# A change to a kernel

A Trainium2 kernel in raw Bass. Each change is traced through the code before it is run; then its result is given, and at the end why.

## The inputs

From the reference program:

~~~python
D_MODEL = 1024
BATCH = 1
SEQ = 2048
DEPTH = 1
DEC_BATCH = 1
DEC_SEQ = 32
PAST_LEN = 512
CHUNK = 64
WINDOW = 128
BAND_CHUNKS = WINDOW // CHUNK
CACHE_WIN = min(WINDOW, PAST_LEN)
HEAD_DIM = 64
N_Q_HEADS = 8
N_KV_HEADS = 2
GQA_GROUP = N_Q_HEADS // N_KV_HEADS
ATT_WIDTH = N_Q_HEADS * HEAD_DIM
KV_WIDTH = N_KV_HEADS * HEAD_DIM
ATT_SCALE = HEAD_DIM ** -0.5
RWKV_HEADS = 8
RWKV_HEAD = 64
RWKV_WIDTH = RWKV_HEADS * RWKV_HEAD
DECAY_LORA = 64
AAA_LORA = 64
GATE_LORA = 128
SHIFT_WIDTH = 3 * RWKV_WIDTH + DECAY_LORA + AAA_LORA + GATE_LORA
SHIFT_SPLITS = (RWKV_WIDTH, 2 * RWKV_WIDTH, 3 * RWKV_WIDTH,
                3 * RWKV_WIDTH + DECAY_LORA, 3 * RWKV_WIDTH + DECAY_LORA + AAA_LORA)
N_BRANCH = 2
GATE_WIDTH = N_BRANCH * D_MODEL
OFF_K = ATT_WIDTH
OFF_V = OFF_K + KV_WIDTH
OFF_RW = OFF_V + KV_WIDTH
OFF_GATE = OFF_RW + SHIFT_WIDTH
IN_WIDTH = OFF_GATE + GATE_WIDTH
D_FF = ((8 * D_MODEL + 3 * 256 - 1) // (3 * 256)) * 256
RMS_EPS = 1e-6
def setup_inputs(seed: int = 0) -> dict:
    key = jax.random.key(seed)
    ks = jax.random.split(key, 32)
    f32 = jnp.float32
    L = DEPTH
    nrm = lambda k, shape, scale: jax.random.normal(k, shape, f32) * scale
    return {
        'x_prompt': nrm(ks[0], (BATCH, SEQ, D_MODEL), 1.0),
        'x_sample': nrm(ks[1], (DEC_BATCH, DEC_SEQ, D_MODEL), 1.0),
        'cache_attn_k': nrm(ks[2], (L, DEC_BATCH, CACHE_WIN, N_KV_HEADS, HEAD_DIM), 1.0),
        'cache_attn_v': nrm(ks[3], (L, DEC_BATCH, CACHE_WIN, N_KV_HEADS, HEAD_DIM), 1.0),
        'state_rwkv': nrm(ks[4], (L, DEC_BATCH, RWKV_HEADS, RWKV_HEAD, RWKV_HEAD), 0.5),
        'state_shift': nrm(ks[5], (L, DEC_BATCH, 1, SHIFT_WIDTH), 1.0),
        'norm1_g': 1.0 + nrm(ks[6], (L, D_MODEL), 0.1),
        'w_in': nrm(ks[7], (L, D_MODEL, IN_WIDTH), D_MODEL ** -0.5),
        'attn_sinks': nrm(ks[8], (L, N_Q_HEADS), 1.0),
        'mu_shift': jax.random.uniform(ks[9], (L, SHIFT_WIDTH), f32),
        'w0': -1.0 + nrm(ks[10], (L, RWKV_WIDTH), 0.5),
        'w2': nrm(ks[11], (L, DECAY_LORA, RWKV_WIDTH), 0.5 * DECAY_LORA ** -0.5),
        'a0': nrm(ks[12], (L, RWKV_WIDTH), 0.1),
        'a2': nrm(ks[13], (L, AAA_LORA, RWKV_WIDTH), 0.5 * AAA_LORA ** -0.5),
        'g2': nrm(ks[14], (L, GATE_LORA, RWKV_WIDTH), GATE_LORA ** -0.5),
        'k_k': 1.0 + nrm(ks[15], (L, RWKV_WIDTH), 0.1),
        'k_a': 1.0 + nrm(ks[16], (L, RWKV_WIDTH), 0.1),
        'r_k': nrm(ks[17], (L, RWKV_HEADS, RWKV_HEAD), 0.1),
        'lnx_g': 1.0 + nrm(ks[18], (L, RWKV_WIDTH), 0.1),
        'lnx_b': nrm(ks[19], (L, RWKV_WIDTH), 0.02),
        'w_branch': nrm(ks[20], (L, N_BRANCH, ATT_WIDTH, D_MODEL), ATT_WIDTH ** -0.5),
        'w_out': nrm(ks[21], (L, D_MODEL, D_MODEL), D_MODEL ** -0.5),
        'norm2_g': 1.0 + nrm(ks[22], (L, D_MODEL), 0.1),
        'w_ffn_gate': nrm(ks[23], (L, D_MODEL, D_FF), D_MODEL ** -0.5),
        'w_ffn_up': nrm(ks[24], (L, D_MODEL, D_FF), D_MODEL ** -0.5),
        'w_ffn_down': nrm(ks[25], (L, D_FF, D_MODEL), D_FF ** -0.5),
        'final_norm_g': 1.0 + nrm(ks[26], (D_MODEL,), 0.1),
    }
def setup_inputs(seed=0):
    import zlib
    import numpy as np
    out = dict(_drawn_inputs(seed))
    spreads = {}
    factors = {'attn_sinks': 8.0, 'lnx_b': 8.0}
    for name, (base, spread) in spreads.items():
        noise = np.random.default_rng([zlib.crc32(name.encode()), seed]).standard_normal(out[name].shape)
        drawn = base * np.exp(spread * noise) if base else spread * noise
        out[name] = __import__('jax').numpy.asarray(drawn.astype(out[name].dtype))
    for name, factor in factors.items():
        out[name] = (out[name] * factor).astype(out[name].dtype)
    return out
~~~

## The kernel

This version passes the check below. Parts that the changes do not touch are left out, as marked.

~~~python
import itertools
from contextlib import ExitStack
import concourse.bass as bass
from concourse import mybir
F32 = mybir.dt.float32
F32R = mybir.dt.float32r
ALU = mybir.AluOpType
ACT = mybir.ActivationFunctionType
AX = mybir.AxisListType.X
D = 1024
CH = 64
NSAMP = 32
KD = D // 128
DFF = 2816
NFF = DFF // 128
GROUPS = (2, 4, 4, 4, 4, 4)
# ... lines 17 to 20 left out
NB = 4
# ... lines 22 to 28 left out
U_GA = NPL
U_BR = U_GA + KD
U_WO = U_BR + 2 * KD
# ... lines 32 to 45 left out
    return MT if b == NB - 1 else BT
def tokens(b):
    own = [(slice(0, BT), slice(CH + b * BT, CH + b * BT + BT))]
    return own + [(slice(BT, MT), slice(0, NSAMP))] if b == NB - 1 else own
def down_order(g, first):
    per = KD // g
    if not first:
        return [(d, k) for d in range(per) for k in range(g)]
    if g == 2:
        return [(0, 0), (1, 0), (2, 0), (0, 1), (1, 1), (2, 1), (3, 0), (3, 1)]
    return [(0, 0), (0, 1), (0, 2), (1, 0), (1, 1), (1, 2), (0, 3), (1, 3)]
def group_unit(s):
    return U_FF + sum(2 * g + KD for g in GROUPS[:s])
# ... lines 59 to 64 stand in the diff
        self.q = []
        self.h, self.cols = (2, HT) if width(b) > BT else (1, BT)
        self.half, self.spread = 0, self.h
    @property
    def last(self):
        return self.q[-1]
class Plan:
    def __init__(self):
        self.quanta, self.tiles, self.units, self.start, self.by = [], [], [], {}, {}
        self.slot, self.again, self.kept = [], [], {}
        for b in range(NB):
            self.begin("A", b)
            alone = NPL - 2 if b == 1 else NPL
            if b == 0:
                self.columns(("A", 0, 0, 0), ("A", 0, 1, 1))
            for i in range(2 if b == 0 else 0, alone):
                self.column("A", b, i, i)
            if alone < NPL:
                self.columns(("A", b, NPL - 2, NPL - 2), ("A", b, NPL - 1, NPL - 1))
            for g in GATES[b]:
                self.begin("G", g)
                at = [("G", g, i, U_GA + i if i < KD else U_BR + 2 * (i - KD)) for i in range(2 * KD)]
                self.columns(*at[:2])
                for c in at[2:-2]:
                    self.column(*c)
                self.columns(*at[-2:])
# ... lines 91 to 97 stand in the diff
            self.columns(("W", b, 0, U_WO), ("W", b, 1, U_WO + 1))
            for i in range(2, KD):
                self.column("W", b, i, U_WO + i)
        self.begin("late", 0)
# ... lines 102 to 114 stand in the diff
            self.piece[2 * (n // KD) + p // 4].append(n)
    def begin(self, stage, b):
        self.start[stage, b] = len(self.quanta)
    def tile(self, stage, b, i):
        t = Tile(stage, b, i, len(self.tiles))
        self.tiles.append(t)
        self.by[stage, b, i] = t
        return t
    def unit(self, source, parts):
        key = tuple(source)
        self.again.append(key in self.kept)
        if parts[0][0].stage in KEPT and key not in self.kept:
            self.kept[key] = len(self.kept)
        self.slot.append(self.kept.get(key))
        self.units.append(source)
        for t, p, k in parts:
            t.q.append(len(self.quanta))
            self.quanta.append((t, p, k))
    def column(self, stage, b, i, n):
        t = self.tile(stage, b, i)
        self.unit([(n, KD, 0)], [(t, k, k) for k in range(KD)])
    def columns(self, one, two):
        (a, na), (z, nz) = ((self.tile(*which), n) for *which, n in (one, two))
        for half in (0, 4):
            parts = [(t, p + k, half + k) for k in range(4) for t, p in ((a, 0), (z, 4))]
            self.unit([(na, 4, half), (nz, 4, half)], parts)
    def ffn(self, b, open_end):
        self.begin("F", b)
        for s, g in enumerate(GROUPS):
            for j in range(g):
                at = [(what, b, sum(GROUPS[:s]) + j, group_unit(s) + 2 * j + i) for i, what in enumerate(("Fg", "Fu"))]
                if s == j == 0:
                    self.columns(*at)
# ... lines 148 to 157 stand in the diff
        stage = "Fd" if half is None else f"Fd{half}"
        per = KD // g
        for first in range(0, KD, per):
            tiles = [self.tile(stage, b, s * KD + first + d) for d in range(per)]
            if half is not None:
                for t in tiles:
                    t.h, t.half = 1, half
            source = [(group_unit(s) + 2 * g + first + d, g, 0) for d in range(per)]
            self.unit(source, [(tiles[d], g * d + k, k) for d, k in down_order(g, first == 0)])
    def split(self, h):
        return 2 * self.fresh.index(h // 2) + h % 2
    def is_kept(self, h):
        return h >= 0 and not self.again[h // 2] and self.slot[h // 2] is not None
# ... lines 171 to 178 left out
def steps(engine, first, sample, final):
# ... lines 180 to 184 left out
    if engine == "V":
        s = ["ce1", "ce2"] * first + by("mx") + ["mx2"] + by("sub") + ["msk"] * (first or sample) + ["sk"]
        s += ["ksl", "n1", "zp"] + ["lwm"] * sample + ["scan", "sum", "den", "rec", "pn", "kt1", "kt2"] + ["ktm"] * sample
# ... lines 188 to 204 left out
    if engine == "A":
        s = ["ksq", "vt", "ksh", "z0", "z1", "z2", "z3", "a0", "a1", "a2", "a3", "ex", "es", "n2", "n3", "pm", "p", "ip"]
# ... lines 207 to 217 left out
class Pair:
    def __init__(self, g, b, before):
        self.g, self.b = g, b
        self.sample, self.first = g == NB * NPAIR, g == 0
# ... lines 222 to 228 left out
        self.base = {e: before.all(e) if before else 0 for e in ENGINES}
        self.before = before
# ... lines 231 to 248 left out
def pairs_of(plan):
    pairs = []
    for g in range(NB * NPAIR + 1):
        pairs.append(Pair(g, min(g // NPAIR, NB - 1), pairs[-1] if pairs else None))
    for b in range(NB):
# ... lines 254 to 258 left out
        for p, after in zip(own, own[1:] + [None]):
# ... lines 260 to 265 left out
        total = sum(w for w, _ in slots)
# ... lines 267 to 278 left out
def run(*streams):
    heads = []
    for i, s in enumerate(streams):
        for tag in s:
            heads.append([tag, i, s])
            break
    while heads:
        head = min(heads, key=lambda x: x[0:2])
# ... lines 287 to 298 left out
def hybrid_layer(nc, x, w, col, mats, loras, kv_cache, st_in, shift_in,
                 y, st_s, st_p, shift_s, shift_p, kv_s, kv_p):
    plan = Plan()
# ... lines 302 to 306 left out
    with ExitStack() as ctx:
# ... lines 308 to 402 left out
        dense = sem("dense_quanta")
# ... lines 404 to 425 left out
        def tile(stage, b, i):
            return plan.by[stage, b, i]
        def freed(t):
            e, n = plan.freed[t.n]
            return evac[e], n
        def bank(t):
            return plan.banks[t.n]
# ... lines 433 to 436 left out
        def sums(b, one):
            return PS[:, 6:8, 0:HT] if b == NB - 1 else PS[:, one, 0:BT]
        def view(ap, b):
            return ap.rearrange("p (h n) -> p h n", h=2) if b == NB - 1 else ap
        def loads(b):
            return 16 * sum(len(tokens(i)) for i in range(b + 1))
# ... lines 443 to 446 left out
        for h in range(2 * len(plan.units)):
            if plan.again[h // 2]:
                piece_loads[h] = 32 * (1 + sum(1 for g in piece_loads if g % 4 == h % 4))
            elif plan.is_kept(h):
                piece_stores[h] = 32 * (1 + sum(1 for g in piece_stores if g % 4 == h % 4))
# ... lines 452 to 462 left out
        SUMS = [("X", 1), ("N", 0), ("F", 0), ("N", 1), ("F", 1), ("N", 2), ("F", 2), ("F0", 3), ("F1", 3)]
        raw_out = [e1, acc]
        ring = [t[:] for t in (e1, acc, accn)] + [xin[:, 4 + i, :] for i in range(4)]
        def share(what, b):
            return slice(HT * int(what[1]), HT * int(what[1]) + HT) if what[1:] else slice(0, width(b))
        def final(what, b, k):
            return tile("Fd" + what[1:], b, (len(GROUPS) - 1) * KD + k)
# ... lines 470 to 492 left out
        def n2_tag(m, k, part):
            what, b = SUMS[m]
            if what == "X":
# ... lines 496 to 500 left out
            if what == "N":
# ... lines 502 to 507 left out
            if part in ("sq", "add"):
                return final(what, b, k).last + {"sq": 2.2, "add": 3.5}[part]
            end = final(what, b, KD - 1).last
            return end + {"ms": 4.9, "ln": 6.2, "ex": 7.4, "t": 10.0 + 3 * k}[part]
        @block.sync
        def _(sp):
# ... lines 514 to 533 left out
            def kept_again():
                for h in piece_loads:
# ... lines 536 to 538 left out
                    sp.wait_ge(dense, plan.piece[h - 4][-1] + 1)
# ... lines 540 to 544 left out
            def x_in():
                for b in range(1, NB):
                    for k in range(KD):
                        yield n2_tag(0, k, "ld") if b == 1 else n1_tag(b, k, "ld")
                        if k == 0 and b > 1:
                            sp.wait_ge(dense, Q["B", b - 1])
# ... lines 551 to 553 left out
            def x_res():
                for b in range(NB):
                    for k in range(KD):
# ... lines 557 to 559 left out
                        elif b < NB - 1:
                            yield n2_tag(mf(b - 1), k, "t") + 16.0
                            sp.wait_ge(y_st[k], 16 * b)
                        else:
                            yield Q["W", b] + 0.4 + 0.8 * k
                            if k == 0:
                                sp.wait_ge(dense, Q["W", b])
                        for own, there in tokens(b):
                            sp.dma_start(xres[b][:, k, own], x[:, k, there]).then_inc(xres_ld[k], 16)
            def gates_out():
                for b in range(NB):
                    for i in range(2 * KD):
                        t = tile("G", b, i)
                        yield t.last + 2.3
                        sp.wait_ge(*freed(t))
                        sp.dma_start(scr[b % 2][:, i, 0:width(b)], gst[:, i % 4, 0:width(b)]).then_inc(g_st[i % KD], 16)
            def gates_in():
                for b in range(NB):
                    T = width(b)
                    for d, k in itertools.product(range(KD), range(2)):
                        if d < 2:
                            yield Q["B", b] + 0.1 + 0.2 * d + 0.1 * k
                            if d == k == 0:
                                p = last_pair(b)
                                for s, e in ((V2, "V2"), (A2, "A2"), (G2, "G2"), (T2, "T2")):
# ... lines 585 to 591 stand in the diff
                        sp.dma_start(buf[:, k, 0:T], scr[b % 2][:, k * KD + d, 0:T]).then_inc(g_ld[d % 2][k], 16)
            def y_out():
                for b in range(NB - 1):
                    for k in range(KD):
                        yield n2_tag(mf(b), k, "t") + 1.0
                        sp.wait_ge(y_done, b * KD + k + 1)
                        for own, there in tokens(b):
                            sp.dma_start(y[:, k, there], xres[b][:, k, own]).then_inc(y_st[k], 16)
                first = CH + (NB - 1) * BT
                for f, cols in enumerate((((0, HT, first),), ((HT, BT, first + HT), (BT, MT, 0)))):
                    for k in range(KD):
                        yield n2_tag(len(SUMS) - 2 + f, k, "t") + 1.0
                        sp.wait_ge(y_done, (NB - 1 + f) * KD + k + 1)
                        for a, z, there in cols:
                            sp.dma_start(y[:, k, there:there + z - a], xlast[:, k, a:z]).then_inc(y_st[k], 16)
            def small():
# ... lines 608 to 625 left out
                sp.wait_ge(*freed(t))
# ... lines 627 to 643 left out
            sp.wait_ge(s_out, 16 * 6)
            for k in range(KD):
                sp.wait_ge(y_st[k], 16 * (NB - 1 + 3))
        @block.tensor
        def _(pe):
            def product():
                for n, (t, p, k) in enumerate(plan.quanta):
                    yield float(n)
                    piece, first = 2 * (n // KD) + p // 4, n == t.q[0]
                    if n == plan.piece[piece][0]:
                        if plan.again[piece // 2]:
                            pe.wait_ge(kept_ld[piece % 4], piece_loads[piece])
                        else:
# ... lines 657 to 667 stand in the diff
                        if t.stage == "A" and b == 0 and t.i < NRAW:
                            mv = (mh[0], ml[0])
                            if t.i == 0:
                                pe.wait_ge(raw_lo, k + 1)
                        elif t.stage == ("G" if b == 1 else "A") and t.i == (NRAW if b == 0 else 0):
                            pe.wait_ge(h_lo, KD * N1[b] + k + 1)
                    elif t.stage in ("Fg", "Fu"):
                        mv = (hh[b], hl[b])
                        if t.stage == "Fg" and t.i == 0:
                            pe.wait_ge(h_lo, KD * N2[b] + k + 1)
                    elif t.stage == "Ba":
                        mv = (ath, atl)
                        if t.i == 0 and first:
                            pe.wait_ge(V, last_pair(b).at("V", "atl"))
                    elif t.stage == "Br":
                        mv = (rwh, rwl)
                        if t.i == 0 and first:
                            pe.wait_ge(A2, last_pair(b).all("A2"))
                            pe.wait_ge(G2, last_pair(b).all("G2"))
                    elif t.stage == "W":
                        mv = (mh[b], ml[b])
                        if t.i == 0:
                            pe.wait_ge(m_lo, KD * b + k + 1)
# ... lines 691 to 696 stand in the diff
                    i = piece % 4
                    for a, (wt, mov) in enumerate(((wh[i], mv[0]), (wh[i], mv[1]), (wl[i], mv[0]))):
                        for f in range(t.h):
                            mm = pe.matmul(PS[:, bank(t) + f, 0:t.cols], wt[:, cols], mov[:, m, (t.half + f) * t.cols:(t.half + f + 1) * t.cols],
                                           start=(first and a == 0), stop=(n == t.last and a == 2))
                    mm.then_inc(dense, 1)
            def norm_sum(b, s, one):
                if b < NB - 1:
                    return pe.matmul(PS[:, one, 0:BT], mat[:, M_ONE], s[:, 0:BT], start=True, stop=True)
                for f in range(2):
                    mm = pe.matmul(PS[:, 6 + f, 0:HT], mat[:, M_ONE], s[:, f * HT:f * HT + HT], start=True, stop=True)
                return mm
            def norms1():
# ... lines 710 to 718 left out
            def norms2():
                for m, (what, b) in enumerate(SUMS):
# ... lines 721 to 723 left out
                    if what[0] == "F" and b >= NB - 2:
                        pe.wait_ge(n1_rs, 2 * len(USES))
                    if what[1:]:
                        pe.matmul(PS[:, 6 + int(what[1]), 0:HT], mat[:, M_ONE], accn[:, share(what, b)],
# ... lines 728 to 733 left out
            def tiles(c, src, dst, bank_, col_, lhs, rhs, j, w_=CH):
# ... lines 735 to 749 left out
            def fronts():
                for pr in pairs:
                    yield from front(pr)
            def tails():
                for pr in pairs:
                    yield from tail(pr)
            def front(pr):
                step = Order(pr, "T")
                W, n, b, prev = pr.w, pr.n, pr.b, pr.before
                def flat(t):
                    return t[:].rearrange("p a w -> p (a w)")[:, 0:4 * W]
                def xsl(plane, r=slice(0, 128), a=0, z=None):
                    return rw[r, plane, pr.c0 + a:pr.c0 + (W if z is None else z)]
# ... lines 763 to 767 left out
                pe.wait_ge(*freed(tile("A", b, NRW + 5)))
                if b == NB - 1:
                    pe.wait_ge(*freed(tile("G", b, 2 * KD - 1)))
# ... lines 771 to 782 left out
                def low_rank(bank_, r, m, plane, j):
                    return pe.matmul(PS[:, bank_, W * j:W * j + W], lora[r, m, 128 * j:128 * j + 128],
                                     xsl(plane, r), start=True, stop=True)
# ... lines 786 to 820 left out
                for j in range(4):
                    for c in pr.chs:
                        mm = tiles(c, own, home, 3 + c, 0, lambda r, j, par: ra[r, j * n + c, 1, :],
# ... lines 824 to 849 left out
                for j in range(4):
                    for c in pr.chs:
                        tiles(c, home, own, 5 + 2 * c, 0, of(yd[c]), of(xe[c]), j)
                for j in range(4):
                    for c in pr.chs:
                        mm = tiles(c, home, own, 5 + 2 * c, 256, of(xe[c]), of(yd[c]), j)
# ... lines 856 to 868 left out
                for j in range(4):
                    for c in pr.chs:
                        tiles(c, own, home, 4 + 2 * c, 0, part(xy[c], 1), part(xy[c], 0), j)
                for j in range(4):
                    for c in pr.chs:
                        tiles(c, own, home, 4 + 2 * c, 256, part(xy[c], 0), part(xy[c], 1), j)
                for j in range(4):
                    for c in pr.chs:
                        mm = tiles(c, own, home, 5 + 2 * c, 0, part(xy[c], 0), of(pts[c][0]), j)
# ... lines 878 to 884 left out
                for j in range(4):
                    for c in pr.chs:
                        tiles(c, home, own, 4 + 2 * c, 0, part(xy4[c], 1), part(xy4[c], 0), j)
                for j in range(4):
                    for c in pr.chs:
                        mm = tiles(c, home, own, 5 + 2 * c, 0, part(xy4[c], 0), of(pts[c][1]), j)
# ... lines 891 to 897 left out
                for j in range(4):
                    for c in pr.chs:
                        mm = tiles(c, own, home, 4 + 2 * c, 0, of(xd[c]), of(pts[c][2]), j)
# ... lines 901 to 903 left out
                for j in range(4):
                    for c in pr.chs:
                        mm = tiles(c, own, away, 3 + 2 * c, 0, lambda r, j, par: xsl(8 + j, r, CH * c, CH * c + CH),
# ... lines 907 to 913 left out
                for j in range(4):
                    for c in pr.chs:
                        mm = tiles(c, home, own, 4 + 2 * c, 0, of(pts[c][3]), lambda r, j, par: mat[r, M_ID, r], j)
# ... lines 917 to 924 left out
                for j in range(4):
                    for c in pr.chs:
                        mm = tiles(c, away, own, 4 + 2 * c, 0, lambda r, j, par: lm[c][r, par, j, CH:128],
# ... lines 928 to 931 left out
                for j in range(4):
                    for c in pr.chs:
                        tiles(c, own, home, 5 + 2 * c, 0, of(yd[c]), of(yo[c]), j)
                for j in range(4):
                    for c in pr.chs:
                        mm = tiles(c, own, home, 5 + 2 * c, 256, of(yo[c]), of(yd[c]), j)
# ... lines 938 to 944 left out
                for j in range(4):
                    for c in pr.chs:
                        tiles(c, home, own, 4 + 2 * c, 0, part(xy[c], 0), part(xy[c], 1), j)
                for j in range(4):
                    for c in pr.chs:
                        mm = tiles(c, home, own, 5 + 2 * c, 0, part(xy[c], 1), of(pts[c][3]), j)
# ... lines 951 to 962 left out
                elif prev:
# ... lines 964 to 966 left out
                for j in range(4):
                    first = tiles(0, own, home, 7, 0, lambda r, j, par: ra[r, j * n, 1, :], of(st), j, CV)
                    mm = tiles(0, own, away, 5, 0, lambda r, j, par: st[r, j, 0:CH], lambda r, j, par: ra[r, j * n, 0, :], j)
# ... lines 970 to 973 left out
                for j in range(4):
                    for c in pr.chs:
                        mm = tiles(c, own, home, 4 + 2 * c, 0, of(xd[c]), of(pts[c][4]), j)
# ... lines 977 to 986 left out
            def tail(pr):
                step = Order(pr, "T2")
                W, n, prev = pr.w, pr.n, pr.before
# ... lines 990 to 992 left out
                for c in pr.chs:
                    if c:
                        yield pr.t("Q1")
                        pe.wait_ge(V2, pr.at("V2", "oO0"))
                        for j in range(4):
                            first = tiles(c, own, home, b1_, 0, lambda r, j, par: ra[r, j * n + c, 1, :], of(st), j, CV)
                            mm = tiles(c, own, away, b0_, 0, lambda r, j, par: st[r, j, 0:CH], lambda r, j, par: ra[r, j * n + c, 0, :], j)
# ... lines 1000 to 1006 left out
                    for j in range(4):
                        mm = tiles(c, home, home, b1_, 0, of(pts[c][5]), of(rhs_[c]), j, CV)
# ... lines 1009 to 1032 left out
        def _(act):
# ... lines 1034 to 1042 left out
            def rounding():
                for h in (2 * u + i for u in plan.fresh for i in range(2)):
# ... lines 1045 to 1047 left out
                    if h >= 4:
                        act.wait_ge(dense, plan.piece[h - 4][-1] + 1)
# ... lines 1050 to 1053 left out
            def shifted():
                for b in range(NB):
                    for i in range(NRW):
                        t = tile("A", b, i)
                        yield max(t.last + 1.05, 20.5 + 1.4 * i) if b == 0 and i < NRAW else t.last + 1.05
                        act.wait_ge(dense, t.last + 1)
# ... lines 1060 to 1073 left out
                    act.wait_ge(*freed(tile("A", b, NRW - 1)))
# ... lines 1075 to 1079 left out
            def gate_tanh():
                for b in range(NB):
                    for i in range(2 * KD):
                        t = tile("G", b, i)
                        yield t.last + 1.05
                        act.wait_ge(dense, t.last + 1)
                        if i >= 4:
                            act.wait_ge(g_st[(i - 4) % KD], 32 * b + 16 * ((i - 4) // KD + 1))
                        elif b == 1:
# ... lines 1089 to 1091 left out
            def merged():
                for b in range(NB):
                    T = width(b)
                    for d in range(KD):
                        yield tile("Br", b, d).last + 3.2
                        act.wait_ge(m_sum, b * KD + d + 1)
                        act.activation(mh[b][:, d, 0:T], acc[:, 0:T], ACT.Copy).then_inc(m_hi, 1)
            def ffn():
                for b in range(NB):
                    T = width(b)
                    for j in range(NFF):
                        t = tile("Fg", b, j)
                        yield t.last + (2.2 if b == NB - 1 else 1.05)
                        act.wait_ge(dense, t.last + 1)
                        if j:
                            act.wait_ge(f_acc, b * NFF + j)
                        if j == 0:
                            act.wait_ge(h_lo, KD * (N2[b] + 1))
                        tanh_table()
                        if b == NB - 1:
                            act.wait_ge(f_s, j + 1)
                            act.activation(e2[:, 0:T], e1[:, 0:T], ACT.Tanh, scale=0.5).then_inc(f_t, 1)
                        else:
                            act.activation(view(e1[:, 0:T], b), psv(t), ACT.Tanh, scale=0.5).then_inc(f_t, 1)
                        yield tile("Fu", b, j).last + (3.4 if b == NB - 1 else 2.3)
                        act.wait_ge(f_acc, b * NFF + j + 1)
                        if j == 0:
# ... lines 1119 to 1124 stand in the diff
            def raw_first():
                for k in range(KD):
                    yield n1_tag(0, k, "rawhi")
                    act.wait_ge(xin_ld[k], loads(0))
                    act.activation(mh[0][:, k, :], xin[:, k, 0:BT], ACT.Copy, scale=cst[:, C_N1 + k:C_N1 + k + 1]).then_inc(raw_hi, 1)
            def norm1():
                for u, b in enumerate(USES):
                    bb = min(b, NB - 1)
                    T = width(bb)
                    for k in range(KD):
                        if b == NB:
                            yield n1_tag(b, k, "rawhi")
                            act.wait_ge(*freed(tile("W", bb, k)))
                            act.wait_ge(dense, free_h(True, b, k))
# ... lines 1139 to 1144 left out
                        else:
                            src = xlast[:, k, 0:T]
                            act.wait_ge(*freed(tile("W", bb, k)))
# ... lines 1148 to 1165 left out
                    for k in range(KD) if b < NB else ():
                        yield n1_tag(b, k, "hi")
                        act.wait_ge(h_t, KD * N1[b] + k + 1)
                        if b:
                            act.wait_ge(dense, free_h(True, b, k))
                        act.activation(hh[bb][:, k, 0:T], nt[k % 2][:, 0:T], ACT.Copy).then_inc(h_hi, 1)
            def norm2(which):
                sq = [acc, e1]
                for m in which:
                    what, b = SUMS[m]
                    own = share(what, b)
                    for k in range(KD):
                        yield n2_tag(m, k, "sq")
                        if what == "X":
                            act.wait_ge(xin_ld[k], loads(b))
                            if k == 0:
                                act.wait_ge(*freed(tile("A", 0, NRAW - 1)))
                        else:
                            act.wait_ge(*freed(tile("W", b, k) if what == "N" else final(what, b, k)))
                        if k == 0 and what == "N" and b == 0:
                            act.wait_ge(h_lo, KD * (N1[1] + 1))
                        if k == 0 and what[0] == "F":
                            act.wait_ge(h_lo, KD * (N2[b] + 1))
                        if k == 1 and what[0] == "F":
                            act.wait_ge(f_lo, NFF * (b + 1))
                        if k == 1 and what == "N":
# ... lines 1192 to 1198 left out
                    if what == "F":
                        act.wait_ge(h_t, KD * (N2[b] + 1))
                    done = sum(KD for w_, _ in SUMS[:m] if w_ == "F")
                    sum_ = PS[:, 6 + int(what[1]), 0:HT] if what[1:] else PS[:, 7, 0:BT]
# ... lines 1203 to 1209 left out
                    for k in range(KD) if what[0] != "F" else ():
                        yield n2_tag(m, k, "hi")
                        act.wait_ge(h_t, KD * (N1 if what == "X" else N2)[b] + k + 1)
                        act.wait_ge(dense, free_h(what == "X", b, k))
                        act.activation(hh[b][:, k, own], ring[k % 7][:, own], ACT.Copy).then_inc(h_hi, 1)
            def fronts():
                for pr in pairs:
                    yield from front(pr)
            def tails():
                for pr in pairs:
                    yield from tail(pr)
            def front(pr):
# ... lines 1222 to 1289 left out
                if pr.before:
                    act.wait_ge(G2, pr.before.all("G2"))
# ... lines 1292 to 1343 left out
        def _(pool):
# ... lines 1345 to 1356 left out
            def fronts():
                for pr in pairs:
                    yield from front(pr)
            def tails():
                for pr in pairs:
                    yield from tail(pr)
            def front(pr):
# ... lines 1364 to 1402 left out
                if pr.before:
                    pool.wait_ge(V2, pr.before.at("V2", "ob"))
# ... lines 1405 to 1418 left out
        def _(dve):
# ... lines 1420 to 1430 left out
                                                op0=ALU.mult, op1=ALU.add)
            def merged_rest():
                for b in range(NB):
                    T = width(b)
                    for d in range(KD):
                        yield tile("Br", b, d).last + 4.4
                        dve.wait_ge(m_hi, b * KD + d + 1)
                        dve.tensor_tensor(ml[b][:, d, 0:T], acc[:, 0:T], mh[b][:, d, 0:T], ALU.subtract).then_inc(m_lo, 1)
            def ffn_rest():
                for b in range(NB):
                    T = width(b)
                    for j in range(NFF):
                        newest = j + 1 in itertools.accumulate(GROUPS)
# ... lines 1444 to 1449 stand in the diff
                    bb = min(b, NB - 1)
                    T = width(bb)
                    for k in range(KD):
                        yield n1_tag(b, k, "lo")
                        dve.wait_ge(h_hi, KD * N1[b] + k + 1)
                        dve.tensor_tensor(hl[bb][:, k, 0:T], nt[k % 2][:, 0:T], hh[bb][:, k, 0:T], ALU.subtract).then_inc(h_lo, 1)
            def norm2_rest():
                for m, (what, b) in enumerate(SUMS):
                    T = width(b)
                    for k in range(KD) if what[0] != "F" else ():
                        yield n2_tag(m, k, "lo")
                        dve.wait_ge(h_hi, KD * (N1 if what == "X" else N2)[b] + k + 1)
                        dve.tensor_tensor(hl[b][:, k, 0:T], ring[k % 7][:, 0:T], hh[b][:, k, 0:T], ALU.subtract).then_inc(h_lo, 1)
            def projections():
                for b in range(NB):
                    for i in range(NRW):
                        t = tile("A", b, i)
                        if b == 0 and i < NRAW:
                            yield max(t.last + 1.05, 20.0 + 1.4 * i)
                            dve.wait_ge(dense, t.last + 1)
# ... lines 1470 to 1486 left out
                    if b:
                        yield t.last + 3.2
                        dve.wait_ge(lmu, b if b < NB - 1 else b + 1)
                        dve.wait_ge(*freed(t))
# ... lines 1491 to 1499 left out
                    for i in range(6):
                        t = tile("A", b, NRW + i)
                        yield t.last + 1.05
                        dve.wait_ge(dense, t.last + 1)
# ... lines 1504 to 1507 left out
                        if i == 4 and b:
                            dve.wait_ge(lead_kv, b)
                        if t.h == 1:
                            dve.tensor_copy(kvp[:, i - 4, CH:KS], psv(t)).then_inc(evac["V"], 1)
                        else:
                            dve.tensor_copy(kvp[:, i - 4, CH:CH + HT], PS[:, k, 0:HT])
                            dve.tensor_copy(kvp[:, i - 4, CH + HT:KS], PS[:, k + 1, 0:BT - HT])
                            dve.tensor_copy(kvp[:, i - 4, KS + CH:KS + CH + NSAMP],
                                            PS[:, k + 1, BT - HT:HT]).then_inc(evac["V"], 1)
            def merged():
                for b in range(NB):
                    T = width(b)
                    buf = gb3 if b == NB - 1 else gb
# ... lines 1521 to 1527 stand in the diff
                                dve.wait_ge(m_sum, b * KD + d)
                            if k == 0 and d == 0 and b == 0:
                                dve.wait_ge(h_lo, KD * (N1[1] + 1))
                            if k == 0 and d == 0 and b:
                                dve.wait_ge(n2_add, (KD - 1) * (mf(b - 1) + 1 if b < NB - 1 else mf(b - 1)))
                            dve.scalar_tensor_tensor(out=view(out[:, 0:T], b), in0=view(buf[d % 2][:, k, 0:T], b), scalar=1.0,
                                                     in1=psv(t), op0=ALU.add, op1=ALU.mult).then_inc(evac["V"], 1)
                        yield t.last + 2.2
                        dve.wait_ge(*freed(t))
                        if b or d:
                            dve.wait_ge(m_lo, b * KD + d)
                        if b and d == 0:
                            dve.wait_ge(f_lo, NFF * b)
                        dve.tensor_tensor(acc[:, 0:T], e1[:, 0:T], e2[:, 0:T], ALU.add).then_inc(m_sum, 1)
            def residual(t, b, k):
                if t.spread > t.h:
                    xr = xlast[:, k, HT * t.half:HT * t.half + HT]
                    dve.scalar_tensor_tensor(out=xr, in0=psv(t), scalar=0.5, in1=xr,
                                             op0=ALU.mult, op1=ALU.add).then_inc(evac["V"], 1)
                    return
                xr = xres[b][:, k, 0:width(b)]
                dve.scalar_tensor_tensor(out=view(xr, b), in0=psv(t), scalar=0.5, in1=view(xr, b),
                                         op0=ALU.mult, op1=ALU.add).then_inc(evac["V"], 1)
            def output():
                for b in range(NB):
                    for k in range(KD):
                        t = tile("W", b, k)
                        yield t.last + 1.05
                        dve.wait_ge(dense, t.last + 1)
                        dve.wait_ge(xres_ld[k], loads(b))
                        residual(t, b, k)
# ... lines 1559 to 1567 stand in the diff
                                continue
                            yield t.last + 2.4
                            dve.wait_ge(f_t, b * NFF + j + 1)
                            dve.scalar_tensor_tensor(out=view(e1[:, 0:T], b), in0=view(e1[:, 0:T], b), scalar=1.0, in1=psv(t),
                                                     op0=ALU.add, op1=ALU.mult).then_inc(evac["V"], 1)
                            u = tile("Fu", b, j)
                            yield max(u.last + 1.05, t.last + 2.5)
                            dve.wait_ge(dense, u.last + 1)
                            dve.wait_ge(*freed(t))
                            if b or j:
                                dve.wait_ge(f_lo, b * NFF + j)
# ... lines 1579 to 1593 stand in the diff
                yield t.last + 1.05
                dve.wait_ge(dense, t.last + 1)
                if j == 0:
                    dve.wait_ge(n1_rs, 2 * len(USES))
                else:
                    dve.wait_ge(f_acc, b * NFF + j)
                dve.tensor_tensor(view(e1[:, 0:T], b), psv(t), r, ALU.mult).then_inc(evac["V"], 1)
                dve.wait_ge(*freed(t))
                dve.sem_inc(f_s, 1)
                yield t.last + 3.4
                dve.wait_ge(f_t, b * NFF + j + 1)
                dve.scalar_tensor_tensor(out=e1[:, 0:T], in0=e2[:, 0:T], scalar=1.0, in1=e1[:, 0:T],
                                         op0=ALU.add, op1=ALU.mult).then_inc(f_v, 1)
                yield max(u.last + 1.05, t.last + 3.5)
                dve.wait_ge(dense, u.last + 1)
# ... lines 1609 to 1611 left out
                dve.wait_ge(*freed(u))
# ... lines 1613 to 1621 left out
            def norm1():
                for u, b in enumerate(USES):
                    T = width(min(b, NB - 1))
                    if b == NB:
                        yield from last_raw(b, u, T)
# ... lines 1627 to 1652 left out
            def norm2(which):
                sq = [acc, e1]
                for m in which:
                    what, b = SUMS[m]
                    own = share(what, b)
# ... lines 1658 to 1663 left out
                    for k in range(KD):
# ... lines 1665 to 1667 left out
                        if what[0] == "F":
                            scaled(xr, xr, C_NF, k, rs[:, own]).then_inc(y_done, 1)
                            continue
                        first, gain = (KD * N1[b], C_N1) if what == "X" else (KD * N2[b], C_N2)
# ... lines 1672 to 1674 left out
            def fronts():
                for pr in pairs:
                    yield from front(pr)
            def tails():
                for pr in pairs:
                    yield from tail(pr)
            def front(pr):
# ... lines 1682 to 1737 left out
                if pr.before:
                    dve.wait_ge(G, pr.before.at("G", "lb"))
# ... lines 1740 to 1755 left out
                step("sum")
                dve.tensor_reduce(m2_, heads(smn), AX, ALU.add).then_inc(V, 1)
                own("sum")
# ... lines 1759 to 1781 left out
                if pr.before:
                    dve.wait_ge(T2, pr.before.at("T2", f"o1{pr.before.chs[-1]}"))
# ... lines 1784 to 1812 left out
                if pr.before:
                    dve.wait_ge(V2, pr.before.at("V2", f"st2{pr.before.chs[-1]}"))
# ... lines 1815 to 1821 left out
                if pr.before:
                    dve.wait_ge(V2, pr.before.at("V2", "on"))
# ... lines 1824 to 1838 left out
                if pr.before:
                    dve.wait_ge(V2, pr.before.at("V2", "gate"))
# ... lines 1841 to 1852 left out
                def grow(name, st_, bank_, k, src, dst):
                    for c in pr.chs:
# ... lines 1855 to 1858 left out
                        for par, what in enumerate(("E", "O")):
                            r = dst(c, par)
                            tt_(f"{name}{what}{c}", pts[c][k][r], pts[c][k - 1][src(c, par)], q8(bank_ + 2, r), ALU.add)
# ... lines 1862 to 1890 left out
            def tail(pr):
# ... lines 1892 to 1919 left out
                for c in pr.chs:
# ... lines 1921 to 1935 left out
                    for what in (output, state) if c == pr.chs[-1] else (state, output):
                        what(c)
# ... lines 1938 to 1978 left out
def kernel(**inputs):
    import numpy as np
    import concourse.bacc as bacc
    from concourse.bass_utils import run_bass_kernel_spmd
# ... lines 1983 to 2002 left out
    first = 0
    for g in GROUPS:
# ... lines 2005 to 2007 left out
        for j in range(KD):
            part = np.zeros((D, 128), f32)
            part[0:128 * g] = a["w_ffn_down"][0][128 * first:128 * (first + g), 128 * j:128 * j + 128]
            units.append(part)
# ... lines 2012 to 2016 left out
    col = np.concatenate([cols(a[n][0]) for n in ("mu_shift", "w0", "a0", "k_k", "k_a")]
# ... lines 2018 to 2057 left out
~~~

## The check

Each version is built for the chip and then run in the instruction-level simulator with its race detector on. The run must end, and the outputs must be finite and agree with the reference within bounds. A version can fail by a data race, a semaphore race, a deadlock, NaN or inf, wrong values, a read of memory that it has not written, or a refusal by the build. The simulator fills memory that was never written with NaN and refuses most reads of bytes that still belong to an earlier tile.

## Change 1, to the kernel above

~~~diff
--- before.py
+++ after.py
@@ -59,6 +59,8 @@
 NU = group_unit(len(GROUPS))
 NRAW = 7
 KEPT = ("G", "Fg", "Fu", "Fd")
+def plane(s, k):
+    return k + 2 if s == 0 else k
 class Tile:
     def __init__(self, stage, b, i, n):
         self.stage, self.b, self.i, self.n = stage, b, i, n
@@ -91,7 +93,11 @@
             if b:
                 self.ffn(b - 1, b == NB - 1)
             self.begin("B", b)
-            for d in range(KD):
+            a0, a1, r0, r1 = (self.tile(what, b, d) for what in ("Ba", "Br") for d in range(2))
+            for one, two, side in ((a0, a1, 0), (r0, r1, 4)):
+                self.unit([(U_BR + 1, 4, side), (U_BR + 3, 4, side)],
+                          [(one, k, k) for k in range(4)] + [(two, 4 + k, k) for k in range(4)])
+            for d in range(2, KD):
                 a, r = self.tile("Ba", b, d), self.tile("Br", b, d)
                 self.unit([(U_BR + 2 * d + 1, KD, 0)], [(a, k, k) for k in range(4)] + [(r, 4 + k, k) for k in range(4)])
             self.begin("W", b)
@@ -102,13 +108,21 @@
         self.down(NB - 2, len(GROUPS) - 1)
         self.ffn(NB - 1, False)
         self.begin("end", 0)
-        self.freed, self.banks = [], []
+        self.freed, self.banks, self.held = [], [], []
+        holder, turn = {}, 0
         count = {"A": 0, "V": 0}
         for t in self.tiles:
             e = "A" if t.stage == "G" else "V"
             count[e] += 1
             self.freed.append((e, count[e]))
-            self.banks.append(2 * (t.n % 3) if t.spread == 2 else t.n % 3)
+            if t.n and self.tiles[t.n - 1].spread != t.spread:
+                turn = 2 if t.spread == 2 else min(range(3), key=lambda k: holder[k].n)
+            first = turn * t.spread
+            turn = (turn + 1) % 3
+            mine = range(first, first + t.spread)
+            self.banks.append(first)
+            self.held.append({holder[k].n for k in mine if k in holder})
+            holder.update({k: t for k in mine})
         self.fresh = [u for u, again in enumerate(self.again) if not again]
         self.piece = [[] for _ in range(2 * len(self.units))]
         for n, (_, p, _) in enumerate(self.quanta):
@@ -148,10 +162,12 @@
                 else:
                     for c in at:
                         self.column(*c)
+                if s == 1 and j == 0:
+                    self.down(b, 0)
             if b == NB - 1 and s == len(GROUPS) - 1:
                 for f in range(2):
                     self.down(b, s, f)
-            elif not (open_end and s == len(GROUPS) - 1):
+            elif s and not (open_end and s == len(GROUPS) - 1):
                 self.down(b, s)
     def down(self, b, s, half=None):
         g = GROUPS[s]
@@ -585,7 +601,7 @@
                                     sp.wait_ge(s, p.all(e))
                         else:
                             t = tile(("Ba", "Br")[k], b, d - 2)
-                            yield t.last + 2.0
+                            yield max(t.last, tile("Br", b, 0).last + 1.3 if d > 2 else 0) + 2.0
                             sp.wait_ge(*freed(t))
                         sp.wait_ge(g_st[d], 32 * (b + 1))
                         buf = (gb3 if b == NB - 1 else gb)[d % 2]
@@ -657,11 +673,8 @@
                             pe.wait_ge(hi_done, plan.split(piece) + 1)
                             pe.wait_ge(lo_done, plan.split(piece) + 1)
                     b = t.b
-                    if first and t.n >= 3:
-                        pe.wait_ge(*freed(plan.tiles[t.n - 3]))
-                        for before in plan.tiles[t.n - 2:t.n]:
-                            if before.spread != t.spread:
-                                pe.wait_ge(*freed(before))
+                    for before in sorted(plan.held[t.n]) if first else ():
+                        pe.wait_ge(*freed(plan.tiles[before]))
                     m = k
                     if t.stage in ("A", "G"):
                         mv = (hh[b], hl[b])
@@ -691,6 +704,7 @@
                     else:
                         mv = (fh[b], fl[b])
                         s = t.i // KD
+                        m = plane(s, k)
                         if t.stage != "Fd1" and n < tile(t.stage, b, s * KD).q[0] + KD:
                             pe.wait_ge(f_lo, NFF * b + sum(GROUPS[:s]) + k + 1)
                     cols = slice(128 * (p % 4), 128 * (p % 4) + 128)
@@ -1119,6 +1133,7 @@
                             for s in range(KD):
                                 act.wait_ge(g_st[s], 32 * (b + 1) if b == NB - 1 else 32 * (b + 2))
                         k = j - sum(g for i, g in enumerate(GROUPS) if sum(GROUPS[:i + 1]) <= j)
+                        k = plane(0 if j < GROUPS[0] else 1, k)
                         act.activation(fh[b][:, k, 0:T], acc[:, 0:T], ACT.Copy).then_inc(f_hi, 1)
                         if b == NB - 1 and j == NFF - 1:
                             log_table()
@@ -1444,6 +1459,7 @@
                         yield tile("Fu", b, j).last + (4.6 if b == NB - 1 else 2.35 if newest else 3.5)
                         dve.wait_ge(f_hi, b * NFF + j + 1)
                         k = j - sum(g for i, g in enumerate(GROUPS) if sum(GROUPS[:i + 1]) <= j)
+                        k = plane(0 if j < GROUPS[0] else 1, k)
                         dve.tensor_tensor(fl[b][:, k, 0:T], acc[:, 0:T], fh[b][:, k, 0:T], ALU.subtract).then_inc(f_lo, 1)
             def norm1_rest():
                 for b in USES[:-1]:
@@ -1521,7 +1537,7 @@
                     for d in range(KD):
                         for what, out, k in (("Ba", e1, 0), ("Br", e2, 1)):
                             t = tile(what, b, d)
-                            yield t.last + 1.05
+                            yield max(t.last, tile("Br", b, 0).last + 1.2 if d else 0) + 1.05
                             dve.wait_ge(dense, t.last + 1)
                             dve.wait_ge(g_ld[d % 2][k], 16 * (b * 4 + d // 2 + 1))
                             if k == 0 and b * KD + d:
@@ -1559,9 +1575,10 @@
             def ffn():
                 for b in range(NB):
                     T = width(b)
-                    j = 0
                     for s, g in enumerate(GROUPS):
-                        for j in range(j, j + g):
+                        for j in range(sum(GROUPS[:s]), sum(GROUPS[:s]) + g):
+                            if s == 1 and j == GROUPS[0] + 1:
+                                yield from down(b, 0)
                             t = tile("Fg", b, j)
                             if b == NB - 1:
                                 yield from scaled_pair(b, j, T)
@@ -1579,15 +1596,17 @@
                             dve.tensor_tensor(view(acc[:, 0:T], b), view(e1[:, 0:T], b), psv(u), ALU.mult).then_inc(f_acc, 1)
                             dve.wait_ge(f_acc, b * NFF + j + 1)
                             dve.sem_inc(evac["V"], 1)
-                        j += 1
-                        for f in ("0", "1") if b == NB - 1 and s == len(GROUPS) - 1 else ("",):
-                            for d in range(KD):
-                                t = tile("Fd" + f, b, s * KD + d)
-                                yield t.last + 1.05
-                                dve.wait_ge(dense, t.last + 1)
-                                if s:
-                                    dve.wait_ge(*freed(tile("Fd", b, s * KD + d - KD)))
-                                residual(t, b, d)
+                        if s:
+                            yield from down(b, s)
+            def down(b, s):
+                for f in ("0", "1") if b == NB - 1 and s == len(GROUPS) - 1 else ("",):
+                    for d in range(KD):
+                        t = tile("Fd" + f, b, s * KD + d)
+                        yield t.last + 1.05
+                        dve.wait_ge(dense, t.last + 1)
+                        if s:
+                            dve.wait_ge(*freed(tile("Fd", b, s * KD + d - KD)))
+                        residual(t, b, d)
             def scaled_pair(b, j, T):
                 t, u = tile("Fg", b, j), tile("Fu", b, j)
                 r = view(nrs[:, 0:T], b)
~~~

### Trace

1. Hunks in order.
- `plane(s, k)`: shifts group 0's two `fh`/`fl` planes to 2 and 3.
- Plan, stage B: tiles Ba0, Ba1, Br0, Br1 are created first, with two half-and-half units; d from 2 keeps the old form.
- Plan, banks: `turn`/`holder` replace `t.n % 3`; `held` lists the tiles whose banks a tile takes over.
- `ffn` plan: `down(b, 0)` moves behind the first pair of group 1.
- `gates_in`: a tag only.
- PE: bank waits now come from `held`; the moving plane is `plane(s, k)`.
- ACT `ffn` and DVE `ffn_rest`: written plane through `plane`.
- DVE `merged`: a tag only.
- DVE `ffn`: `down` is split out and called for s = 0 before j = 3.

2. Planes. For j = 0, 1 the old k is 0, 1, so planes 2, 3. For j = 2..5 k is 0..3 (2 is subtracted), so planes 0..3. j = 21: the subtraction is 2+4+4+4+4 = 18, k = 3. Writers and the reader use one formula: ACT and DVE pass `0 if j < GROUPS[0] else 1`, PE passes `s = t.i // KD`. Every index stays within 0..3, as before. They agree.

3. Can j = 4 overwrite plane 2 before down(b, 0) has read it? The write follows `act.wait_ge(f_acc, b * NFF + j + 1)`, and that f_acc follows `dve.wait_ge(dense, u.last + 1)` for Fu 4. In the quanta, Fg2, Fu2, the eight Fd tiles, Fg3, Fu3, Fg4, Fu4 follow one another. Matmuls complete in program order, so dense past Fu4 means that the Fd reads are over. The write at j = 2 goes to plane 0, which down(b, 0) does not read. That closes by the dense wait.

4. Down's data wait: `f_lo` at NFF*b + 0 + k + 1, at most NFF*b + 2. It needs j = 0 and 1 only, both produced before. For s = 0 the first unit's order is (0,0),(1,0),(2,0),(0,1)..., within `q[0] + KD`. Good.

5. DVE order in `ffn`: j = 0, 1, 2, then down(b, 0), then j = 3, 4, 5, then down(b, 1). The plan's tiles: Fg0 Fu0 Fg1 Fu1 Fg2 Fu2, Fd0..7, Fg3... Evacuations match tile order, which matters because one counter `evac["V"]` serves them all. For the last block, `("0", "1")` applies only at s = 5, as in the plan.

6. That same counter has to be checked for stage B. The plan's line: `a0, a1, r0, r1 = (self.tile(what, b, d) for what in ("Ba", "Br") for d in range(2))`. The outer loop is `what`, so creation order is Ba0, Ba1, Br0, Br1. `self.freed` is filled by `for t in self.tiles: ... count[e] += 1; self.freed.append((e, count[e]))`. With N earlier V tiles, freed is: Ba0 = N+1, Ba1 = N+2, Br0 = N+3, Br1 = N+4, Ba2 = N+5, Br2 = N+6.

7. DVE `merged` still loops `for d in range(KD)` outside and `for what, out, k in (("Ba", e1, 0), ("Br", e2, 1))` inside, each with `.then_inc(evac["V"], 1)`. Evacuation order: Ba0 raises V to N+1, Br0 to N+2, Ba1 to N+3, Br1 to N+4. The counts for Ba1 and Br0 are swapped against the plan.

8. What waits on those values? After the inner loop at d = 0, `t` is Br0 and the code emits `dve.wait_ge(*freed(t))`, which is V >= N+3. Only N+2 increments precede it from this stream. The third, Ba1's, stands behind this wait in the same generator and on the same in-order queue.

9. Could another stream put an increment in before the wait? The new tag for Ba1 is `max(t.last, Br0.last + 1.2) + 1.05`, at least Br0.last + 2.25, after the wait's Br0.last + 2.2, and the generator's order forces it anyway. Other V evacuations come from A, F and W tiles. A and F tiles before stage B are already inside N. W tiles come later in the plan, and their DVE instructions are tagged behind the W quanta. Stage G tiles count in `evac["A"]`. Some evacuation lines are left out, but the plan gives each V tile one count, and all tiles after Br1 need DVE to go on: W waits on `m_lo`, which needs `m_sum`, which is issued just after the stuck wait. So V stays at N+2.

10. First occurrence: b = 0, d = 0. Ba0 and Br0 are evacuated, then DVE waits for N+3 for ever. At d = 1 the old loop would have been consistent (Br1 = N+4), but it is not reached.

11. Does a race come sooner? In one-bank tiles, Ba0, Ba1, Br0 take banks x, x+1, x+2; Br1 takes x again and waits for Ba0 = N+1, correct. Ba2 takes x+1, `held` names Ba1, and PE waits for V >= N+2, which Br0's evacuation meets. PE then overwrites Ba1's unread bank. The conflicting DVE read of Ba1 sits behind the stuck wait and never issues, so the two writes are both on PE, in program order. The fault is latent behind the hang. `gates_in` for d = 3, k = 0 waits for Ba1 at N+2, likewise early; its load into `gb[1]` could overtake Ba1's read of that buffer, but that read never issues either.

12. Bank turns: going from spread 1 to spread 2 gives `turn = 2`, banks 4 and 5; `held` takes the holders if present. Going back, `min(range(3), ...)` finds banks 0..2 all held. `held` covers both banks of a two-bank tile, and a set over `holder` misses no last owner. The front stages' use of banks 3 to 7 lies partly in left-out lines; no verdict rests there.

13. Units: `(one, k, k)` and `(two, 4 + k, k)` with sources of 4 chunks from side 0 or 4; the Ba unit draws chunks 0..3 of both columns, the Br unit chunks 4..7. Layout and moving plane k agree.

14. Weighing: the swapped freed counts make DVE wait for its own later increment in the first block, on every schedule. The early release of Ba1's bank and gate buffer is real but needs reads that the stuck queue never issues. The forecast is a deadlock at the first merge of stage B.

Verdict before the run: it deadlocks (chance of passing: 3 in 100).

### Result

The version deadlocked.

~~~text
DeadlockException: Deadlock detected!
simulate(): machine quiescent with 31 timeline(s) still parked — deadlock:
  core 0 I-29278: parked on SemWait { wait: SyncWait { sync_type: semaphore, id: 161, ant_name: Some("m_sum"), wait_mode: sem_ge_imm, wait_value: Some(1), wait_reg: None }, receive_overhead_ns: 8 }
  core 0 I-33028: parked on SemWait { wait: SyncWait { sync_type: semaphore, id: 188, ant_name: Some("pe_front"), wait_mode: sem_ge_imm, wait_value: Some(145), wait_reg: None }, receive_overhead_ns: 8 }
  core 0 I-34337: parked on SemWait { wait: SyncWait { sync_type: semaphore, id: 116, ant_name: Some("dve_evac"), wait_mode: sem_ge_imm, wait_value: Some(23), wait_reg: None }, receive_overhead_ns: 7 }
  core 0 I-635: parked on SemWait { wait: SyncWait { sync_type: semaphore, id: 116, ant_name: Some("dve_evac"), wait_mode: sem_ge_imm, wait_value: Some(23), wait_reg: None }, receive_overhead_ns: 0 }
  core 0 I-7388: parked on SemWait { wait: SyncWait { sync_type: semaphore, id: 116, ant_name: Some("dve_evac"), wait_mode: sem_ge_imm, wait_value: Some(23), wait_reg: None }, receive_overhead_ns: 29 }
[cut]
~~~

## Trying a fix

Steps 6 to 8 found it. The printed widths give N = 20, so the parked `dve_evac` >= 23 is Br0's planned count, and `m_sum` >= 1 follows. The repair must number the tiles in `merged`'s order; doing that where they are created also corrects Ba1's early release.

~~~diff
--- before.py
+++ after.py
@@ -94,5 +94,5 @@
                 self.ffn(b - 1, b == NB - 1)
             self.begin("B", b)
-            a0, a1, r0, r1 = (self.tile(what, b, d) for what in ("Ba", "Br") for d in range(2))
+            a0, r0, a1, r1 = (self.tile(what, b, d) for d in range(2) for what in ("Ba", "Br"))
             for one, two, side in ((a0, a1, 0), (r0, r1, 4)):
                 self.unit([(U_BR + 1, 4, side), (U_BR + 3, 4, side)],
~~~

Ba0, Br0, Ba1, Br1 now get N+1 to N+4, the order in which `merged` evacuates them, while the quanta keep both Ba tiles first. Br1 still reuses only Ba0's bank. The new risk is the last block: Ba0 takes banks 4 and 5 and Ba1 takes 2 and 3 before the waits for `A2` and `G2`, and the last pair's tail likely still uses some high bank. That left-out part keeps the forecast moderate. Chance of passing: 66 in 100.

The patched version passed the check.

The run confirms that the one-line patch cures the fault in the simulator; it was not run on a chip. Both paired units keep their order. Banks follow creation order, so in the first three blocks Ba1 reuses the bank of the last tile created before stage B and waits for it. The forecast's "new risk" is partly false: Ba0 had banks 4 and 5 already. The tail's banks were guessed at left-out lines.

## Why change 1 failed

`self.freed` counts V tiles in creation order, so that order must equal the order in which DVE evacuates them, whatever order the quanta take. The rule comes from the code. Before the change, the loop over `d` created each Ba with its Br, as `merged` takes them. A chip would hang too: the Trainium skill's hang page names unsatisfiable semaphore waits as a cause.

The trace in hindsight. The forecast was right, and steps 6 to 8 decided it.

Step 11 is partly false: "its load into `gb[1]` could overtake Ba1's read of that buffer". SP first meets d = 2, k = 1, which waits for Br0 at N+3. Only Ba1's evacuation brings V to N+3, so the later load cannot overtake that read, and here it never issues. Step 14 repeats the error where it calls the early release of Ba1's gate buffer real; only the early release of the bank is.

Step 11's other fault, Ba2 released at N+2 onto Ba1's bank, stands in the failing code. The patched version lacks it: Ba2 takes Br0's bank, which N+2 rightly frees, and Ba1's count is N+3.

Step 9's rest on left-out evacuation lines is settled by the deadlock: nothing else raised the counter to N+3. Step 12 left the banks of the front stages open. The deadlock does not settle that; the patched version's pass shows no conflict in the simulator for its own bank order.

To carry over. When a change reorders tile creation under a shared evacuation counter, list the counts that creation order assigns beside the order in which the consuming loop increments, and check each wait in that loop against increments already issued on its own queue. Check also that no wait elsewhere for a tile's count can be met before that tile's own increment.
